# A change to a kernel

A Trainium2 kernel in raw Bass. Each change is traced through the code before it is run; then its result is given, and at the end why.

## The inputs

From the reference program:

~~~python
D_MODEL = 1024
BATCH = 1
SEQ = 512
DEPTH = 2
GRID_W = 64
CTX_LEN = 256
N_MIXERS = 4
N_PER_TYPE = tuple(len(range(m, DEPTH, N_MIXERS)) for m in range(N_MIXERS))
NORM_EPS = 1e-6
CHUNK = 64
HG_DK = 128
HG_HEADS = D_MODEL // HG_DK
HG_DV = D_MODEL // HG_HEADS
HG_WIDTH = HG_HEADS * HG_DK
AT_HD = 64
AT_HEADS = D_MODEL // AT_HD
AT_KV_HEADS = AT_HEADS // 4
AT_GROUP = AT_HEADS // AT_KV_HEADS
AT_Q_DIM = AT_HEADS * AT_HD
AT_KV_DIM = AT_KV_HEADS * AT_HD
AT_QKV_DIM = AT_Q_DIM + 2 * AT_KV_DIM
AT_WINDOW = 128
AT_BLOCK = 128
ROPE_BASE = 10000.0
AXIS_DIM = AT_HD // 2
RT_DK = 256
RT_HEADS = D_MODEL // RT_DK
RT_DV = 2 * RT_DK
RT_QK_DIM = RT_HEADS * RT_DK
RT_V_DIM = RT_HEADS * RT_DV
RT_IN_DIM = 2 * RT_QK_DIM + 2 * RT_V_DIM
RW_HEAD = 64
RW_HEADS = D_MODEL // RW_HEAD
RW_DECAY_LORA = max(32, int(round(1.8 * D_MODEL ** 0.5 / 32)) * 32)
RW_AAA_LORA = max(32, int(round(1.8 * D_MODEL ** 0.5 / 32)) * 32)
RW_GN_EPS = 64e-5
D_FF = 2816
F32 = jnp.float32
~~~

The reference program's inputs, by name, type and shape:

~~~text
x: float32 [1, 512, 1024]
c: float32 [1, 1024]
ctx: float32 [1, 256, 1024]
c_ctx: float32 [1024]
ada_w: float32 [2, 1024, 6144]
ada_b: float32 [2, 6144]
norm1_g: float32 [2, 1024]
norm2_g: float32 [2, 1024]
ffn_w_up: float32 [2, 1024, 5632]
ffn_conv_w: float32 [2, 3, 3, 2816]
ffn_conv_b: float32 [2, 2816]
ffn_w_down: float32 [2, 2816, 1024]
hg_w_in: float32 [1, 1024, 5120]
hg_lb_logits: float32 [3, 1024]
hg_norm_g: float32 [1, 128]
hg_w_out: float32 [1, 1024, 1024]
at_w_qkv: float32 [1, 1024, 1536]
at_b_qkv: float32 [1, 1536]
at_sink: float32 [1, 16]
at_w_out: float32 [1, 1024, 1024]
rt_w_in: float32 [0, 1024, 6144]
rt_decay_exp: float32 [0, 2, 4]
rt_w_out: float32 [0, 2048, 1024]
rw_mix: float32 [0, 6, 1024]
rw_w_rkv: float32 [0, 3, 1024, 1024]
rw_w0: float32 [0, 2, 1024]
rw_w1: float32 [0, 2, 1024, 64]
rw_w2: float32 [0, 2, 64, 1024]
rw_a0: float32 [0, 2, 1024]
rw_a1: float32 [0, 2, 1024, 64]
rw_a2: float32 [0, 2, 64, 1024]
rw_g1: float32 [0, 1024, 160]
rw_g2: float32 [0, 160, 1024]
rw_k_k: float32 [0, 1024]
rw_k_a: float32 [0, 1024]
rw_r_k: float32 [0, 16, 64]
rw_ln_w: float32 [0, 1024]
rw_ln_b: float32 [0, 1024]
rw_w_out: float32 [0, 1024, 1024]
final_norm_g: float32 [1024]
~~~

## The kernel

This version passes the check below. Parts that the changes do not touch are left out, as marked.

~~~python
from contextlib import ExitStack
import concourse.bass as bass
from concourse import mybir
F32 = mybir.dt.float32
F32R = mybir.dt.float32r
BF16 = mybir.dt.bfloat16
U8 = mybir.dt.uint8
ALU = mybir.AluOpType
ACT = mybir.ActivationFunctionType
AX = mybir.AxisListType
P = 128
D = 1024
KC = D // P
CTX, LAT = 256, 512
TOK = CTX + LAT
NCH = TOK // P
CCH = CTX // P
FF = 2816
FC = FF // P
GROUPS = (8, 8, 6)
HEADS = 8
GRID_H, GRID_W = LAT // 64, 64
EPS = 1e-6
LEVELS = 7
# ... lines 25 to 31 left out
T_HG, T_HGO = 0, 5 * HEADS
T_FF0 = T_HGO + KC
FF_TILES = 2 * FC + len(GROUPS) * KC
T_AT = T_FF0 + FF_TILES
T_ATO = T_AT + 12
T_FF1 = T_ATO + KC
# ... lines 38 to 43 stand in the diff
SMALL = {}
_at = 0
for _n, _w in (("c", 2 * KC), ("ada_b", 96), ("n1", 16), ("n2", 16), ("conv", 10 * (2 * FC + 1)),
# ... lines 47 to 49 left out
NSMALL = _at
class Tally:
    def __init__(self, base=0):
        self.n = base
    def add(self, n=1):
        self.n += n
        return self
    def now(self, back=0):
        return self.n - back
    def some(self, back=0):
        return self.n - back > 0
    def times(self, m, plus):
# ... lines 62 to 68 stand in the diff
            return scope.enter_context(nc.sbuf_tensor(name, shape, dt))
        def sem(name):
            return ctx.enter_context(nc.semaphore(name))
# ... lines 72 to 76 left out
        HH = sb("HH", [P, KC, TOK], F32R)
        HL = sb("HL", [P, KC, TOK], F32R)
        Y = sb("Y", [P, KC, TOK])
        with ExitStack() as s:
            WR = [sb(f"WR{i}", [P, KC, P], F32, s) for i in range(NB)]
        WL = [sb(f"WL{i}", [P, KC, P], F32R) for i in range(NB)]
        WH = [sb(f"WH{i}", [P, KC, P], F32R) for i in range(NB)]
# ... lines 84 to 90 stand in the diff
        sqrt_set = sb("sqrt_set", [P, 1])
        masks = sb("masks", [P, LEVELS + 1, P], U8)
        small = sb("small", [P, NSMALL])
        sig_c = sb("sig_c", [P, KC, 2])
        silu_w = sb("silu_w", [P, KC, 32])
        fold = sb("fold", [P, 2])
        ada = sb("ada", [P, 96, 2])
# ... lines 98 to 108 left out
        ada_b = part("ada_b")
# ... lines 110 to 114 left out
        with ExitStack() as s:
            AD0 = sb("AD0", [P, 4 * ADA_FIRST - 4, 2, 512], F32, s)
            row0 = sb("row0", [P, 512], F32, s)
        with ExitStack() as s:
# ... lines 119 to 125 left out
            RB = sb("RB", [P, TOK], F32, s)
# ... lines 127 to 130 left out
        with ExitStack() as s:
            GH = sb("GH", [P, max(GROUPS), TOK], F32R, s)
            GL = sb("GL", [P, max(GROUPS), TOK], F32R, s)
            UW = (GRID_H + 2) * (GRID_W + 2)
            UP = [sb(f"UP{i}", [P, UW + CTX + 2], F32, s) for i in range(2)]
            ACC = [sb(f"ACC{i}", [P, TOK], F32, s) for i in range(2)]
            row2 = sb("row2", [P, 512], F32, s)
        with ExitStack() as s:
            KH = [sb(f"KH{i}", [P, TOK], F32R, s) for i in range(2)]
            KO = [sb(f"KO{i}", [P, TOK], F32R, s) for i in range(2)]
            QH = [sb(f"QH{i}", [P, 4, LAT], F32R, s) for i in range(2)]
            QO = [sb(f"QO{i}", [P, 4, LAT], F32R, s) for i in range(2)]
# ... lines 143 to 155 left out
        SLOT = [ctx.enter_context(nc.psum_tensor(f"slot{i}", [P, 1024], F32)) for i in range(2)]
        MA = ctx.enter_context(nc.psum_tensor("MA", [P, 1024], F32))
        MB = ctx.enter_context(nc.psum_tensor("MB", [P, 1024], F32))
        LAT_SLOTS = [t[:, a:a + LAT] for t in (SLOT[0], SLOT[1], MA) for a in (0, 512)]
        NS = len(LAT_SLOTS)
# ... lines 161 to 178 stand in the diff
        sq_ready, sq_added = sem("sq_ready"), sem("sq_added")
        ss_ready, std_ready = sem("ss_ready"), sem("std_ready")
        rstd_ready, rstd_spread = sem("rstd_ready"), sem("rstd_spread")
        normed, hi_ready, lo_ready = sem("normed"), sem("hi_ready"), sem("lo_ready")
        dve_step = sem("dve_step")
        gate_sig = sem("gate_sig")
        level_ready, scores_done, scores_read = sem("level_ready"), sem("scores_done"), sem("scores_read")
        keys_ready, keys_mixed = sem("keys_ready"), sem("keys_mixed")
        v_turned, v_ready = sem("v_turned"), sem("v_ready")
        kq_final, k_turned, kt_ready = sem("kq_final"), sem("k_turned"), sem("kt_ready")
        kv_done, states_ready = sem("kv_done"), sem("states_ready")
        early_hi, early_lo = sem("early_hi"), sem("early_lo")
        o_done, o_squared, o_evac, y_ready = sem("o_done"), sem("o_squared"), sem("o_evac"), sem("y_ready")
        conv_done, gelu_done, g_hi, g_lo = sem("conv_done"), sem("gelu_done"), sem("g_hi"), sem("g_lo")
        taps_ready = sem("taps_ready")
        rope_sum, rope_hi, roped = sem("rope_sum"), sem("rope_hi"), sem("roped")
        nsink_ready, edge_ready = sem("nsink_ready"), sem("edge_ready")
        at_scores, row_max, probs_ready, probs_scaled = sem("at_scores"), sem("row_max"), sem("probs_ready"), sem("probs_scaled")
        sink_col, rden_ready = sem("sink_col"), sem("rden_ready")
# ... lines 198 to 205 stand in the diff
        def half(t, plane, s, which):
            return t[:, plane, :].rearrange("p (n two s) -> p n two s", two=2, s=s)[:, :, which, :]
# ... lines 208 to 216 left out
        UNITS = [(i, bi, r, half) for i in range(2) for bi in range(LAT // P) for r in range(4) for half in range(2)]
# ... lines 218 to 221 left out
        def chunks(u):
            return 2 + window(UNITS[u][1])[1]
        def fifths(u):
            return sum(1 for j in range(0, u, 4) if chunks(j) == 5)
# ... lines 226 to 247 stand in the diff
        @block.sync
        def _(sp):
            sp.dma_start(small[:, :], small_in).then_inc(small_in_done, 16)
            sp.dma_start(ident[:, :], ident_in).then_inc(ident_in_done, 16)
            sp.dma_start(X[:, :, :], x_in).then_inc(x_in_done, 16)
            for i in range(4):
                sp.dma_start(AR[i][:, :, :], ada_in[i].rearrange("p (f o) -> p f o", f=2)).then_inc(ada0_in[0], 16)
# ... lines 255 to 266 stand in the diff
                sp.dma_start(WR[t % NB][:, :, :], w_in[t]).then_inc(w_in_done[t % NB], 16)
                for _ in range(PIECES.get(t, 0)):
                    load_piece(n)
                    n += 1
                if t == T_AT + 2:
                    for s in range(2):
                        sp.wait_ge(evacuated[s], T_AT // 2)
                    sp.dma_start(rope[:, :, :], rope_in).then_inc(rope_done, 16)
                    sp.dma_start(rotm[:, :], rot_in).then_inc(rope_done, 16)
                    sp.dma_start(tri[:, :, :], tri_in).then_inc(rope_done, 16)
            for c in range(KC):
                sp.wait_ge(out_scaled, c + 1)
                sp.dma_start(out[:, c, :], Y[:, c, CTX:TOK]).then_inc(out_sent, 16)
            sp.wait_ge(out_sent, 16 * KC)
        @block.gpsimd
        def _(pool):
            def split_heads():
                pool.wait_ge(tile_done, T_HGO)
                for h in range(HEADS - 1):
                    pool.wait_ge(y_ready, h + 1)
                    pool.tensor_scalar(HH[:, h, :], Y[:, h, :], 1.0, 0.0, ALU.mult, ALU.add).then_inc(early_hi, 1)
                    pool.wait_ge(early_hi, h + 1)
                    pool.tensor_tensor(HL[:, h, :], Y[:, h, :], HH[:, h, :].bitcast(F32), ALU.subtract).then_inc(early_lo, 1)
            split_heads()
            def sink_columns():
                pool.wait_ge(nsink_ready, 1)
                for u in range(len(UNITS)):
# ... lines 294 to 297 left out
                    pool.tensor_scalar(PB[u % NPB][:, n * P:n * P + 1], nsink[:, hd:hd + 1], 1.0, 0.0, ALU.mult, ALU.add).then_inc(sink_col, 1)
# ... lines 299 to 302 left out
            def scaled_probs(u):
                n = chunks(u) * P
                pool.wait_ge(rden_ready, u + 1)
                pool.tensor_scalar(PB[u % NPB][:, 0:n], PB[u % NPB][:, 0:n], rden[u % 4][:, :], 1.0, ALU.mult, ALU.mult).then_inc(probs_scaled, 1)
            pool.wait_ge(tile_done, T_AT + 12)
            sink_columns()
        @block.tensor
# ... lines 310 to 316 stand in the diff
                assert tile.now() % 2 == s
                tile.add()
                pe.wait_ge(w_split, tile.now())
                if tile.some(2):
                    pe.wait_ge(evacuated[s], tile.half(2))
# ... lines 322 to 329 left out
            def both_halves(s, k, hi, lo, kn=KC):
                w = tile.now(1) if (tile.now(1)) % 2 == s else tile.now(2)
                for part, (wt, x) in enumerate(((WH, hi), (WH, lo), (WL, hi))):
                    for po, to, _ in spans(TOK):
                        last = mm(SLOT[s][:, po], wt[w % NB][:, k, :], x[:, k, to], start=(k == 0 and part == 0), stop=(k == kn - 1 and part == 2))
                if k == kn - 1:
                    last.then_inc(tile_done, 1)
# ... lines 337 to 366 left out
            def more_tiles(pairs, tokens, hi, lo, kn=KC):
                for _ in range(pairs):
                    full_tile(0, tokens, hi, lo, kn)
                    full_tile(1, tokens, hi, lo, kn)
            def ada_turn():
                pe.wait_ge(ada_copied, rows.now())
# ... lines 373 to 402 stand in the diff
                    last = mm(dst[:, c:c + 1], src[:, c * P:(c + 1) * P], ones[:, :], start=True, stop=True)
                last.then_inc(ss_ready, 1)
            def spread(first):
                pe.wait_ge(rstd_ready, stats.now())
# ... lines 407 to 409 left out
            def keep_busy(n):
                for _ in range(n):
                    mm(MA[:, 512:768], ident[:, :], small[:, 0:256], start=True, stop=True)
            def norm_pe(first, more=True):
                sums.add(KC - 1)
# ... lines 415 to 421 stand in the diff
                spread(first)
# ... lines 423 to 428 stand in the diff
                    if g == 0:
                        last = ada_products(lambda f: AR[k + f // 2][:, f % 2, :], k)
                    else:
                        last = ada_products(lambda f: AD0[:, 4 * g - 4 + k + f // 2, f % 2, :], k)
# ... lines 433 to 437 left out
                if g == ADA_FIRST - 2:
                    sums.add(KC - 1)
                    pe.wait_ge(sq_added, sums.now())
                    token_sums(SSQ, 0)
            pe.wait_ge(ada_ready, rows.now())
            spread(0)
            level, head, scored, mixed = Tally(), Tally(), Tally(), Tally()
            def level_scores(b, n):
# ... lines 446 to 456 left out
                for c in range(NCH):
                    for j in range(P // w):
                        i = 1 - j if n == LEVELS - 1 else j
                        at, to = c * P + i * w, c * P + j * w
# ... lines 461 to 468 left out
            def value_turn(b):
                for c in range(NCH):
                    last = turn(MB[:, chunk(c)], VT[:, c * P:(c + 1) * P], ident[:, :])
# ... lines 472 to 478 stand in the diff
                        pe.wait_ge(scores_read, scored.now())
                    for c in range(NCH):
                        last = turn(dst[:, chunk(c)], KK[b][:, plane, c * P:(c + 1) * P], ident[:, :])
                    last.then_inc(k_turned, 1)
                for n, (kt, dst, order) in enumerate(((RF, MB, FWD), (RB, MA, BWD))):
                    pe.wait_ge(kt_ready, head.times(2, n - 1))
# ... lines 485 to 488 left out
            def outputs(b):
                pe.wait_ge(states_ready, head.times(2, 0))
# ... lines 491 to 505 left out
            def head_step(b, parity, tail=True, project=True):
                def between(n):
                    if tail and n == 0:
                        key_value(1 - b)
                    if tail and n == 1:
                        outputs(1 - b)
                    if n == 2:
                        if tail:
                            head_sums()
                        level_scores(b, -1)
                    if n == 3:
                        if tail:
                            head_spread()
                        level_scores(b, 0)
                    if n == 4:
                        if tail:
                            pe.wait_ge(y_ready, head.now())
                        head.add()
                        value_turn(b)
                    if n >= 4:
# ... lines 526 to 535 stand in the diff
                        if n % 2 == 0:
                            begin_tile(s)
                        half_tile(s, n % 2, HH, HL, hg=True)
                    elif 2 <= n < HEADS + 1:
                        pe.wait_ge(early_lo, n - 1)
                        head_products(n - 2)
                    between(n)
            def head_products(k):
# ... lines 544 to 549 stand in the diff
                full_tile(j % 2, TOK, HH, HL, hg=True)
            head_step(0, 1, tail=False)
            for _ in range(3):
                head_step(1, 0)
                head_step(0, 1)
            for s in range(2):
                pe.wait_ge(evacuated[s], T_HGO // 2)
# ... lines 557 to 564 left out
            pe.wait_ge(lo_ready, parts.now())
# ... lines 566 to 568 left out
            def feed_forward():
                gated.add(2)
                for g, n in enumerate(GROUPS):
                    if g == 0:
# ... lines 573 to 579 stand in the diff
                        if k in (0, n - 1):
                            pe.wait_ge(g_lo, gated.now(k == 0))
# ... lines 582 to 592 stand in the diff
            vals = Tally(HEADS)
# ... lines 594 to 609 left out
            def at_scores_of(k):
                i, bi, r, _ = UNITS[2 * k]
# ... lines 612 to 623 left out
            def at_turn(u):
                _, bi, r, part = UNITS[u]
# ... lines 626 to 630 left out
                if chunks(u) == 5:
                    if u % 4 == 0 and fifths(u):
                        pe.wait_ge(last_ready, fifths(u))
                    at = (2 * (r % 2) + part) * P
                    last = turn(SLOT[1][:, at:at + P], PB[u % NPB][:, 4 * P:5 * P], ident[:, :])
                last.then_inc(p_turned, 1)
            def at_values(v, cs):
                i, bi, _, _ = UNITS[8 * v]
                first, n = window(bi)
                at = [0, 1] + [CCH + first + j for j in range(n)]
# ... lines 641 to 727 left out
        def _(act):
            go = nc.scalar.activation
            tile, squares, norms, stats = Tally(), Tally(), Tally(), Tally()
# ... lines 731 to 746 left out
            def skip_tiles(n):
                split_high(tile.now() + n - 1 + AHEAD)
                tile.add(n)
            def token_std(scale, first, src=MA):
                stats.add()
                act.wait_ge(ss_ready, stats.now())
                go(std6[:, first:NCH], src[:, first:NCH], ACT.Sqrt, bias=eps_t[:, :], scale=scale).then_inc(std_ready, 1)
            def square(c, t):
                if c >= 2:
                    act.wait_ge(sq_added, added.now() + max(1, c - 2))
                go(SQ[c % 2][:, t], X[:, c, t], ACT.Square).then_inc(sq_ready, 1)
            def norm_act(tokens, shift, tiles=None, early=False, ring=None):
# ... lines 759 to 776 left out
                for c in range(KC):
# ... lines 778 to 780 left out
                    act.wait_ge(normed, norms.now())
# ... lines 782 to 792 stand in the diff
                    go(HH[:, c, t], Y[:, c, t], ACT.Copy).then_inc(hi_ready, 1)
            head = Tally()
            def decays(b, plane, s):
                next_tile()
                go(FD[b][:, plane, :], SLOT[s][:, HG0:HG1], ACT.Sigmoid)
                go(KK[b][:, 1 - plane, :], SLOT[s][:, HG0:HG1], ACT.Sigmoid, scale=-1.0).then_inc(evacuated[s], 1)
            def query(s, h):
                next_tile()
                go(Q[:, :], SLOT[s][:, HG0:HG1], ACT.Copy, scale=oml[:, h:h + 1]).then_inc(evacuated[s], 1)
            mixes, scores = Tally(), Tally()
            def mix_keys(b, n):
# ... lines 804 to 807 left out
                if n or scores.some():
                    act.wait_ge(scores_done, scores.times(LEVELS + 1, n))
# ... lines 810 to 813 left out
            def values(s):
                next_tile()
                go(VT[:, :], SLOT[s][:, HG0:HG1], ACT.Copy).then_inc(evacuated[s], 1)
            def gate(s, h):
                next_tile()
                go(Y[:, h, :], SLOT[s][:, HG0:HG1], ACT.Sigmoid).then_inc(gate_sig, 1)
            def value_copy(b):
                act.wait_ge(v_turned, head.now())
                go(V[:, :], MB[:, PC0:PE0], ACT.Copy).then_inc(v_ready, 1)
            def key_copies():
                for n, (dst, src) in enumerate(((RF, MB), (RB, MA))):
                    act.wait_ge(k_turned, head.times(2, n - 1))
                    go(dst[:, :], src[:, PC0:PE0], ACT.Copy).then_inc(kt_ready, 1)
            def output_copies():
                act.wait_ge(o_done, head.now())
                go(RF[:, :], MB[:, PC0:PE0], ACT.Square).then_inc(o_squared, 1)
                go(V[:, :], MB[:, PC0:PE0], ACT.Copy, scale=hgn).then_inc(o_evac, 1)
            def head_step(b, parity, h, tail=True, project=True):
                s = parity
                mix_keys(b, 0)
                if project:
                    split_high(tile.now() + AHEAD)
                if tail:
                    key_copies()
                    output_copies()
                if project:
                    decays(1 - b, FORE, s)
                if tail:
                    token_std(1.0 / P, 0, MB)
                if project:
                    decays(1 - b, BACK, 1 - s)
                mix_keys(b, 1)
                head.add()
                value_copy(b)
                mix_keys(b, 2)
                if project:
                    query(s, h + 1)
                mix_keys(b, 3)
                mix_keys(b, 4)
                if project:
                    values(1 - s)
                mix_keys(b, 5)
                if project:
# ... lines 857 to 863 stand in the diff
            for c in range(KC):
                square(c, slice(0, TOK))
# ... lines 866 to 872 stand in the diff
            norm_act(TOK, SH1 * KC, early=True)
# ... lines 874 to 885 left out
            token_std(1.0 / P, 0, MB)
            act.wait_ge(y_ready, HEADS)
            mixer_hi(TOK, HEADS - 1)
# ... lines 889 to 895 stand in the diff
                        freed.add()
                        conv_n.add()
                        act.wait_ge(taps_ready, conv_n.now())
                        lat, cx = padded(UP[b])
                        go(lat[:, 1:1 + GRID_H, 1:1 + GRID_W], SLOT[0][:, PL0:PE0].rearrange("p (h w) -> p h w", w=GRID_W), ACT.Copy)
                        if tokens == TOK:
                            go(cx[:, 1:1 + CTX], SLOT[0][:, PC0:PL0], ACT.Copy)
                        t0 = TOK - tokens
# ... lines 904 to 924 stand in the diff
                def spread_out(b):
# ... lines 926 to 934 left out
                    grid, _ = padded(UP[b])
                    go(grid[:, 1:1 + GRID_H, 1:1 + GRID_W], u.rearrange("p (h w) -> p h w", w=GRID_W), ACT.Copy)
                    go(ACC[b][:, CTX:TOK], u, ACT.Identity, scale=cw[b][:, 4:5], bias=cw[b][:, 9:10]).then_inc(slot_free[f % NS], 1)
                    lat.add(2)
                    tile.add()
                def gate_chunk(i, b, back):
                    f = lat.now(1 + 2 * back)
                    act.wait_ge(conv_done, conv_n.now(back))
                    go(ACC[b][:, CTX:TOK], ACC[b][:, CTX:TOK], ACT.Gelu).then_inc(gelu_done, 1)
                    act.wait_ge(slot_free[f % NS], f // NS + 1)
                    go(GH[:, i, CTX:TOK], ACC[b][:, CTX:TOK], ACT.Copy).then_inc(g_hi, 1)
# ... lines 946 to 996 left out
            def at_copy(u):
                _, _, r, part = UNITS[u]
# ... lines 999 to 1026 left out
        def _(dve):
            tt, ts, stt, cp = nc.vector.tensor_tensor, nc.vector.tensor_scalar, nc.vector.scalar_tensor_tensor, nc.vector.tensor_copy
            tile, steps, rows, stats = Tally(), Tally(), Tally(), Tally()
# ... lines 1030 to 1057 left out
            tt(silu_w[:, :, 0:2], c_in, sig_c[:, :, :], ALU.mult).then_inc(silu_ready, 1)
# ... lines 1059 to 1062 left out
            link(tt(lbv[:, :], lbt[:, 0, :], lbt[:, 3, :], ALU.mult))
            link(ts(oml[:, :], lbv[:, :], -1.0, 1.0, ALU.mult, ALU.add))
            def ada_add(j):
# ... lines 1066 to 1071 stand in the diff
                    return
                dve.wait_ge(sq_ready, squares.now() + c + 1)
# ... lines 1074 to 1077 left out
            def token_rstd(first):
                stats.add()
                dve.wait_ge(std_ready, stats.now())
                nc.vector.reciprocal(rstd6[:, first:NCH], std6[:, first:NCH]).then_inc(rstd_ready, 1)
            dve.wait_ge(ident_in_done, 16)
            link(tt(fold[:, :], ident[:, 0:2], ident[:, 32:34], ALU.add))
            link(tt(fold[:, :], fold[:, :], ident[:, 64:66], ALU.add))
            tt(fold[:, :], fold[:, :], ident[:, 96:98], ALU.add).then_inc(fold_ready, 1)
# ... lines 1086 to 1092 left out
            def norm_dve(tokens, gain, scale, shift, early=False):
                t = slice(TOK - tokens, TOK)
# ... lines 1095 to 1100 stand in the diff
                dve.wait_ge(rstd_spread, stats.now())
                if scale is None:
                    for c in range(KC):
                        stt(Y[:, c, t], X[:, c, t], gain[:, c:c + 1], MB[:, PL0:PE0], ALU.mult, ALU.mult).then_inc(out_scaled, 1)
# ... lines 1105 to 1127 left out
            def mixer_lo(tokens, first=0):
                t = slice(TOK - tokens, TOK)
                for c in range(first, KC):
# ... lines 1131 to 1137 stand in the diff
                    dve.wait_ge(tile_done, tile.now())
# ... lines 1139 to 1145 stand in the diff
                    dve.wait_ge(tile_done, tile.now())
                    for po, to, v in spans(tokens):
                        last = stt(X[:, c, to], SLOT[c % 2][:, po], ada[:, gate + c, v:v + 1], X[:, c, to], ALU.mult, ALU.add)
# ... lines 1149 to 1154 stand in the diff
                tile.add(2)
                dve.wait_ge(evacuated[parity], tile.half())
                tile.add()
                dve.wait_ge(evacuated[1 - parity], tile.half())
# ... lines 1159 to 1207 left out
            def states(b):
                settle()
                for n, (st, plane, src, order) in enumerate(((SF, FORE, MB, FWD), (SB, BACK, MA, BWD))):
                    dve.wait_ge(kv_done, head.times(2, n - 1))
# ... lines 1212 to 1220 left out
            def head_out(h):
                dve.wait_ge(rstd_spread, stats.now())
                link(tt(V[:, :], V[:, :], MB[:, PC0:PE0], ALU.mult))
                y = Y[:, h:h + 1, :].rearrange("p o t -> p (o t)")
                tt(y, y, V[:, :], ALU.mult).then_inc(y_ready, 1)
            def gate(s, h):
                dve.wait_ge(gate_sig, gates.add().now())
# ... lines 1228 to 1234 stand in the diff
                if project:
                    split_low(first + 2)
# ... lines 1237 to 1242 stand in the diff
                take(LEVELS)
                for n in range(LEVELS):
                    merge_keys(b, n)
                    if tail and n == 0:
                        head_out(h - 1)
                    merge_queries(b, n, taken.now() + 1)
                    take(n)
# ... lines 1250 to 1257 stand in the diff
            dve.wait_ge(masks_in_done, 16)
            mark(cp(masks[:, :, :].rearrange("p n t -> p (n t)"), mask_stage))
# ... lines 1260 to 1276 stand in the diff
                t0 = TOK - tokens
                for b in range(2):
# ... lines 1279 to 1285 stand in the diff
                        dve.wait_ge(evacuated[0], tile.half())
                        conv_n.add()
                        cp(cw[1 - b][:, :], conv[:, i * 2 + (n0 + b + 1):i * 2 + (n0 + b + 1) + 1, :].rearrange("p o t -> p (o t)")).then_inc(taps_ready, 1)
                        lat, cx = padded(UP[b])
                        acc = ACC[b][:, CTX:TOK].rearrange("p (h w) -> p h w", w=GRID_W)
                        taps = [k for k in range(9) if k != 4]
                        dve.wait_ge(taps_ready, conv_n.now())
                        for j, k in enumerate(taps):
                            if tokens == TOK and j < 2:
                                o = 2 * j
                                mark(stt(ACC[b][:, 0:CTX], cx[:, o:o + CTX], cw[b][:, 3 + o:4 + o], ACC[b][:, 0:CTX], ALU.mult, ALU.add))
                            if j == 4:
                                split_low(tile.now() + AHEAD)
                            dy, dx = k // 3, k % 3
                            ins = stt(acc, lat[:, dy:dy + GRID_H, dx:dx + GRID_W], cw[b][:, k:k + 1], acc, ALU.mult, ALU.add)
                            if j < len(taps) - 1:
                                link(ins)
                            else:
                                ins.then_inc(conv_done, 1)
                        tile.add()
# ... lines 1306 to 1331 stand in the diff
                    nc.vector.memset(UP[b][:, :], 0.0).then_inc(g_lo, 1)
                def gate_mult(b, back):
# ... lines 1334 to 1336 left out
                    tt(ACC[b][:, CTX:TOK], ACC[b][:, CTX:TOK], LAT_SLOTS[f % NS], ALU.mult).then_inc(slot_free[f % NS], 1)
                def gate_low(i, b, back):
                    dve.wait_ge(g_hi, conv_n.now(back))
                    tt(GL[:, i, CTX:TOK], ACC[b][:, CTX:TOK], GH[:, i, CTX:TOK].bitcast(F32), ALU.subtract).then_inc(g_lo, 1)
                def convolve(n, i, n0):
# ... lines 1342 to 1348 left out
                    grid, _ = padded(UP[b])
# ... lines 1350 to 1410 left out
            def rope_low(n):
                i, j = n // 5, n % 5
                hi, lo = (KH[i][:, CTX:TOK], KO[i][:, CTX:TOK]) if j == 0 else (QH[i][:, j - 1, :], QO[i][:, j - 1, :])
# ... lines 1414 to 1428 left out
            def edges(bi):
                at = 5 if bi == 0 else 0
# ... lines 1431 to 1446 left out
            def at_evac(v):
                i, bi, _, _ = UNITS[8 * v]
# ... lines 1449 to 1471 left out
def kernel(**inputs):
# ... lines 1473 to 1496 left out
    def feed(layer):
        up, down = a["ffn_w_up"][layer], a["ffn_w_down"][layer]
        u, v = tiles(up[:, :FF]), tiles(up[:, FF:])
        out, at = [], 0
        for n in GROUPS:
# ... lines 1502 to 1504 left out
            at += n
        return out
    hg = tiles(a["hg_w_in"][0]).reshape(5, HEADS, P, KC, P)
# ... lines 1508 to 1514 stand in the diff
    order = [g * 4 + r for kt in range(2) for g in (2 * kt, 2 * kt + 1) for r in range(4)]
    packed = {
        "c": cc.reshape(KC, P, 2).transpose(1, 0, 2).reshape(P, 2 * KC),
# ... lines 1518 to 1523 left out
    small = np.concatenate([packed[n].astype(f, copy=False) for n in SMALL], axis=1)
    assert small.shape[1] == NSMALL
    i = np.arange(P)
    masks = np.zeros((P, LEVELS + 1, P), f)
# ... lines 1528 to 1532 left out
    row, col = (t // GRID_W).astype(f), (t % GRID_W).astype(f)
# ... lines 1534 to 1538 left out
    tri = np.zeros((P, 3, P), np.float32)
    tri[:, 0] = np.where(i[None] >= i[:, None], 0.0, -1e30)
    tri[:, 1] = np.where(i[None] <= i[:, None], 0.0, -1e30)
# ... lines 1542 to 1548 stand in the diff
    nc = bacc.Bacc("TRN2", target_bir_lowering=False, num_devices=1)
    aps = [nc.dram_tensor(f"in_{n}", v.shape, mybir.dt.from_np(v.dtype), kind="ExternalInput").ap() for n, v in arrays.items()]
# ... lines 1551 to 1555 left out
~~~

## The check

Each version is built for the chip and then run in the instruction-level simulator with its race detector on. The run must end, and the outputs must be finite and agree with the reference within bounds. A version can fail by a data race, a semaphore race, a deadlock, NaN or inf, wrong values, a read of memory that it has not written, or a refusal by the build. The simulator fills memory that was never written with NaN and refuses most reads of bytes that still belong to an earlier tile.

## Change 1, to the kernel above

~~~diff
--- before.py
+++ after.py
@@ -38,6 +38,8 @@
 TILES = T_FF1 + FF_TILES
 ADA_GROUPS = 24
 ADA_FIRST = 4
+MODS = 4 * (ADA_GROUPS - ADA_FIRST)
+FF_MODS = ((2,) * KC, (2,) * KC, (1, 1) + (0,) * (KC - 2))
 NB = 3
 AHEAD = 2
 SH1, SC1, G1, SH2, SC2, G2 = range(6)
@@ -62,7 +64,7 @@
         return m * self.n + plus
     def half(self, back=0, unit=1):
         return unit * ((self.n - back + 1) // 2)
-def trunk(nc, small_in, x_in, ada_in, w_in, ident_in, masks_in, rope_in, rot_in, tri_in, out):
+def trunk(nc, small_in, x_in, ada_in, adat_in, w_in, ident_in, masks_in, rope_in, rot_in, tri_in, out):
     ctx = ExitStack()
     with ctx:
         def sb(name, shape, dt=F32, scope=ctx):
@@ -84,7 +86,10 @@
         with ExitStack() as s:
             rope = sb("rope", [P, 2, LAT], F32, s)
             PB += [sb(f"PB{i}", [P, 5 * P + 1], F32, s) for i in range(3, 7)]
-        AR = [sb(f"ada_raw{i}", [P, 2, 512]) for i in range(4)]
+        with ExitStack() as s:
+            AR = [sb(f"ada_raw{i}", [P, 2, 512], F32, s) for i in range(4)]
+        AT = [sb(f"ada_turned{i}", [P, D]) for i in range(2)]
+        SILU = sb("silu", [P, 2, D])
         ident = sb("ident", [P, P])
         ones = sb("ones", [P, 1])
         eps_t = sb("eps_t", [P, 1])
@@ -161,18 +166,19 @@
         mask_stage = Y[:, 6:8, :].rearrange("p c t -> p (c t)")[:, 0:(LEVELS + 1) * P]
         SQ = [Y[:, 0, :], Y[:, 1, :]]
         SSQ = Y[:, 2, :]
+        UNREAD = Y[:, 7, 0:D // 2].bitcast(BF16)
         NT = [Y[:, 3, :], Y[:, 4, :]]
         small_in_done, x_in_done, rope_done = sem("small_in_done"), sem("x_in_done"), sem("rope_done")
         ident_in_done, masks_in_done = sem("ident_in_done"), sem("masks_in_done")
         ada0_in = [sem(f"ada0_in{i}") for i in range(ADA_FIRST)]
         ada0_used = sem("ada0_used")
         w_in_done = [sem(f"w_in_done{i}") for i in range(NB)]
-        piece_in = [sem(f"piece_in{i}") for i in range(4)]
+        piece_in = [sem(f"piece_in{i}") for i in range(2)]
         w_hi_done, w_split = sem("w_hi_done"), sem("w_split")
         tile_done = sem("tile_done")
         evacuated = [sem(f"evacuated{i}") for i in range(2)]
         slot_free = [sem(f"slot_free{i}") for i in range(NS)]
-        pair_used = sem("pair_used")
+        ada_made, silu_spread, silu_copied = sem("ada_made"), sem("silu_spread"), sem("silu_copied")
         sig_ready, silu_ready, lb_shifted = sem("sig_ready"), sem("silu_ready"), sem("lb_shifted")
         fold_ready = sem("fold_ready")
         ada_copied, ada_turned, ada_ready = sem("ada_copied"), sem("ada_turned"), sem("ada_ready")
@@ -198,8 +204,6 @@
         p_turned, pt_ready, last_ready, pv_done, at_out = sem("p_turned"), sem("pt_ready"), sem("last_ready"), sem("pv_done"), sem("at_out")
         out_scaled, out_sent = sem("out_scaled"), sem("out_sent")
         BACK, FORE = 0, 1
-        def ada_row(n):
-            return row0 if n < ADA_FIRST else RB if n < ADA_FIRST + HEADS else row2
         def of_level(t, at, tokens, s):
             whole = t[:, :, :]
             return bass.AP(whole.tensor, whole.offset + at, [list(whole.ap[0]), [2 * s, tokens // (2 * s)], [TOK + s, 2], [1, s]])
@@ -226,22 +230,23 @@
         def spans(layer_tokens):
             lat = (slice(PL0, PE0), slice(CTX, TOK), 0)
             return [(slice(PC0, PL0), slice(0, CTX), 1), lat] if layer_tokens == TOK else [lat]
+        def mod_tiles():
+            at = [t for h in range(HEADS - 1) for t in [5 * h + 6] * 2]
+            at += [T_HGO + j for j in (0, 0, 1, 1, 2, 3, 4, 5, 6, 7)]
+            t = T_FF0
+            for g, n in enumerate(GROUPS):
+                at += [t + 2 * i + 1 for i in range(n)]
+                t += 2 * n
+                at += [t + j for j in range(KC) for _ in range(FF_MODS[g][j])]
+                t += KC
+            assert len(at) == MODS
+            return at
         def pieces_after():
-            after, n, t = {}, 4 * ADA_FIRST, 5
-            for h in range(HEADS - 1):
-                after[t + 1], after[t + 2] = 2, 2
-                t += 5
-            after[t + 1], after[t + 2] = 2, 2
-            t = T_FF0 + 4
-            for g, chunks in enumerate(GROUPS):
-                for j in range(2 * chunks - 4 * (g == 0)):
-                    after[t + j] = 1
-                t += 2 * chunks - 4 * (g == 0)
-                if g < 2:
-                    for j in range(2, 6):
-                        after[t + j] = 1
-                t += KC
-            assert n + sum(after.values()) == 4 * ADA_GROUPS
+            after, at, last = {}, mod_tiles(), 0
+            for i, t in enumerate(at):
+                x = t + 2 if i >= 2 and at[i - 2] >= t - 1 else t + 1
+                assert x >= last
+                after[x], last = after.get(x, 0) + 1, x
             return after
         PIECES = pieces_after()
         block = ctx.enter_context(nc.Block())
@@ -255,12 +260,11 @@
             for g in range(1, ADA_FIRST):
                 sp.dma_start(AD0[:, 4 * g - 4:4 * g, :, :], ada_in[4 * g:4 * g + 4].rearrange("n p (f o) -> p n f o", f=2)).then_inc(ada0_in[g], 16)
             sp.dma_start(mask_stage, masks_in).then_inc(masks_in_done, 16)
-            n = 4 * ADA_FIRST
+            n = 0
             def load_piece(n):
-                i = n - 4 * ADA_FIRST
-                if i >= 4:
-                    sp.wait_ge(pair_used, i // 2 - 1)
-                sp.dma_start(AR[i % 4][:, :, :], ada_in[n].rearrange("p (f o) -> p f o", f=2)).then_inc(piece_in[i % 4], 16)
+                if n >= 2:
+                    sp.wait_ge(ada_made, 2 * (n - 1))
+                sp.dma_start(AT[n % 2][:, :], adat_in[n]).then_inc(piece_in[n % 2], 16)
             for t in range(TILES):
                 if t >= NB:
                     sp.wait_ge(tile_done, t - NB + 1)
@@ -310,7 +314,7 @@
         def _(pe):
             mm = nc.tensor.matmul
             turn = nc.tensor.transpose
-            tile, rows, pieces, stats, sums, parts = Tally(), Tally(), Tally(), Tally(), Tally(), Tally()
+            tile, rows, stats, sums, parts = Tally(), Tally(), Tally(), Tally(), Tally()
             def chunk(c):
                 return slice(PC0 + c * P, PC0 + (c + 1) * P)
             def begin_tile(s):
@@ -373,30 +377,13 @@
                 if rows.some(1):
                     pe.wait_ge(ada_ready, rows.now(1))
                 for m in range(4):
-                    last = mm(MB[:, 512 + 2 * m:514 + 2 * m], ada_row(rows.now(1))[:, m * P:(m + 1) * P], fold[:, :], start=True, stop=True)
+                    last = mm(MB[:, 512 + 2 * m:514 + 2 * m], row0[:, m * P:(m + 1) * P], fold[:, :], start=True, stop=True)
                 last.then_inc(ada_turned, 1)
             def ada_products(src, k):
                 for f in range(4):
                     c = 2 * k + f
                     last = mm(MB[32 * f:32 * f + 32, 0:512], silu_w[:, c, :], src(f), start=(k == 0), stop=(k == 2))
                 return last
-            def ada_pair(k):
-                i = pieces.now()
-                pieces.add(2)
-                for j in range(i, i + 2):
-                    pe.wait_ge(piece_in[j % 4], 16 * (j // 4 + 1))
-                ada_products(lambda f: AR[(i + f // 2) % 4][:, f % 2, :], k).then_inc(pair_used, 1)
-                if k == 2:
-                    rows.add()
-            def ada_tiles(trips, tokens, hi, lo, kn=KC):
-                for _ in range(trips):
-                    for j in range(4):
-                        begin_tile(j % 2)
-                        for k in range(kn):
-                            both_halves(j % 2, k, hi, lo, kn)
-                            if j % 2 and k == 3:
-                                ada_pair(j - 1)
-                    ada_turn()
             def token_sums(src, first, dst=MA):
                 stats.add()
                 for c in range(first, NCH):
@@ -415,7 +402,6 @@
                 if more:
                     keep_busy(6)
                 pe.wait_ge(sq_added, sums.now())
-                pe.wait_ge(ada_ready, rows.now())
                 token_sums(SSQ, first)
                 if more:
                     keep_busy(1)
@@ -423,6 +409,11 @@
                 if more:
                     keep_busy(7)
             pe.wait_ge(silu_ready, 1)
+            pe.wait_ge(ident_in_done, 16)
+            for v in range(2):
+                for c in range(KC):
+                    last = mm(SLOT[v][:, c * P:(c + 1) * P], silu_w[:, c, v:v + 1].to_broadcast([P, P]), ident[:, :], start=True, stop=True)
+                last.then_inc(silu_spread, 1)
             for g in range(ADA_FIRST):
                 pe.wait_ge(ada0_in[g], 16 if g else 64)
                 for k in (0, 2):
@@ -472,7 +463,6 @@
                 last.then_inc(v_turned, 1)
             def key_value(b):
                 pe.wait_ge(kq_final, head.now())
-                pe.wait_ge(ada_ready, rows.now())
                 pe.wait_ge(v_ready, head.now())
                 for plane, dst in ((0, MB), (1, MA)):
                     if dst is MA:
@@ -526,10 +516,6 @@
                         level_scores(b, n - 3)
                     if n == 5:
                         pe.wait_ge(v_ready, head.now())
-                    if n in (6, 8):
-                        ada_pair(n - 6)
-                    if n == 9:
-                        ada_turn()
                 for n in range(10):
                     if project:
                         s = (parity + n // 2) % 2
@@ -544,6 +530,7 @@
                 for s in range(2):
                     for half in range(2):
                         products(s, half, k, HH, HL)
+            pe.wait_ge(silu_copied, 2)
             first_tiles(TOK, hg=True)
             third_tile(TOK, hg=True)
             for j in range(3, 5):
@@ -573,7 +560,7 @@
                         first_tiles(TOK)
                         third_tile(TOK)
                         full_tile(1, TOK, HH, HL)
-                    ada_tiles(n // 2 - (g == 0), TOK, HH, HL)
+                    more_tiles(n - 2 * (g == 0), TOK, HH, HL)
                     gated.add(n)
                     begin_tile(0)
                     for k in range(n):
@@ -582,11 +569,7 @@
                         for half in range(2):
                             products(0, half, k, GH, GL, n)
                     full_tile(1, TOK, GH, GL, n)
-                    if g < 2:
-                        ada_tiles(1, TOK, GH, GL, n)
-                        more_tiles(1, TOK, GH, GL, n)
-                    else:
-                        more_tiles(KC // 2 - 1, TOK, GH, GL, n)
+                    more_tiles(KC // 2 - 1, TOK, GH, GL, n)
             norm_pe(0)
             feed_forward()
             norm_pe(0)
@@ -782,11 +765,6 @@
                     for _, to, v in spans(tokens):
                         last = go(HH[:, c, to], NT[c % 2][:, to], ACT.Identity, bias=ada[:, shift + c, v:v + 1])
                     last.then_inc(hi_ready, 1)
-            def ada_copy():
-                rows.add()
-                act.wait_ge(pair_used, rows.times(2, -2 * ADA_FIRST))
-                go(ada_row(rows.now(1))[:, 0:512], MB[:, 0:512], ACT.Copy).then_inc(ada_copied, 1)
-            rows = Tally(ADA_FIRST)
             def mixer_hi(tokens, first=0):
                 t = slice(TOK - tokens, TOK)
                 for c in range(first, KC):
@@ -857,7 +835,6 @@
                     split_high(tile.now() + AHEAD)
                 mix_keys(b, 6)
                 scores.add()
-                ada_copy()
                 if project:
                     gate(s, h + 1)
             act.wait_ge(x_in_done, 16)
@@ -866,7 +843,11 @@
             added.add(KC - 1)
             for g in range(ADA_FIRST):
                 act.wait_ge(ada0_used, g + 1)
-                go(ada_row(g)[:, :], MB[:, 0:512], ACT.Copy).then_inc(ada_copied, 1)
+                go(row0[:, :], MB[:, 0:512], ACT.Copy).then_inc(ada_copied, 1)
+                if g == 0:
+                    for v in range(2):
+                        act.wait_ge(silu_spread, v + 1)
+                        go(SILU[:, v, :], SLOT[v][:, :], ACT.Copy).then_inc(silu_copied, 1)
                 if g == ADA_FIRST - 2:
                     token_std(1.0 / D, 0)
             split_high(1)
@@ -889,7 +870,7 @@
             tile.add(KC)
             def feed_forward(tokens):
                 freed.add(2)
-                def body(i, adds):
+                def body(i):
                     for b in range(2):
                         next_tile()
                         act.wait_ge(g_lo, freed.now(1))
@@ -904,21 +885,17 @@
                         go(ACC[b][:, t0:TOK], SLOT[0][:, PE0 - tokens:PE0], ACT.Identity, scale=cw[b][:, 4:5], bias=cw[b][:, 9:10]).then_inc(evacuated[0], 1)
                         split_high(tile.now() + AHEAD)
                         tile.add()
-                        if b == 1 and adds:
-                            ada_copy()
                         act.wait_ge(conv_done, conv_n.now())
                         go(ACC[b][:, t0:TOK], ACC[b][:, t0:TOK], ACT.Gelu).then_inc(gelu_done, 1)
                         act.wait_ge(evacuated[1], tile.half())
                         go(GH[:, i * 2 + b:i * 2 + b + 1, t0:TOK].rearrange("p o t -> p (o t)"), ACC[b][:, t0:TOK], ACT.Copy).then_inc(g_hi, 1)
                 for g, n in enumerate(GROUPS):
                     for i in range(n // 2):
-                        body(i, int(i >= int(g == 0)))
+                        body(i)
                     if g == len(GROUPS) - 1:
                         tile.add(KC)
                         continue
-                    skip_tiles(6)
-                    ada_copy()
-                    skip_tiles(2)
+                    skip_tiles(KC)
             def lat_feed_forward():
                 freed.add(2)
                 lat = Tally()
@@ -1066,6 +1043,23 @@
                 dve.wait_ge(ada_turned, rows.now())
                 tt(ada[:, j:j + 4, :], MB[:, 512:520].rearrange("p (m v) -> p m v", v=2),
                    ada_b[:, j:j + 4].unsqueeze(2).to_broadcast([P, 4, 2]), ALU.add).then_inc(ada_ready, 1)
+            mods = Tally()
+            def modulation(n=1):
+                for _ in range(n):
+                    i = mods.now()
+                    mods.add()
+                    j = 4 * ADA_FIRST + i
+                    if i == 0:
+                        dve.wait_ge(silu_copied, 2)
+                    dve.wait_ge(piece_in[i % 2], 16 * (i // 2 + 1))
+                    for v in range(2):
+                        if i + v:
+                            dve.wait_ge(ada_made, 2 * i + v)
+                        nc.vector.tensor_tensor_reduce(UNREAD, AT[i % 2][:, :], SILU[:, v, :], 1.0, ada_b[:, j:j + 1],
+                                                       ALU.mult, ALU.add, ada[:, j, v:v + 1]).then_inc(ada_made, 1)
+            def modulated():
+                if mods.now():
+                    dve.wait_ge(ada_made, 2 * mods.now())
             def add_square(c, tokens):
                 t = slice(TOK - tokens, TOK)
                 if c == 0:
@@ -1095,6 +1089,7 @@
                 squares.add(KC)
                 if scale is not None:
                     dve.wait_ge(ada_ready, rows.now())
+                    modulated()
                     link(stt(coef[:, :, :], ada[:, scale:scale + KC, :], 1.0, gain.unsqueeze(2).to_broadcast([P, KC, 2]), ALU.add, ALU.mult))
                 if not early:
                     token_rstd((TOK - tokens) // P)
@@ -1131,7 +1126,8 @@
                     his.add()
                     dve.wait_ge(hi_ready, his.now())
                     tt(HL[:, c, t], Y[:, c, t], HH[:, c, t].bitcast(F32), ALU.subtract).then_inc(lo_ready, 1)
-            def residual(tokens, gate):
+            def residual(tokens, gate, adds):
+                modulated()
                 for c in range(KC):
                     split_low(tile.now() + AHEAD)
                     tile.add()
@@ -1139,7 +1135,9 @@
                     for po, to, v in spans(tokens):
                         last = stt(X[:, c, to], SLOT[c % 2][:, po], ada[:, gate + c, v:v + 1], X[:, c, to], ALU.mult, ALU.add)
                     last.then_inc(evacuated[c % 2], 1)
-            def last_residual(tokens, gate):
+                    modulation(adds[c])
+            def last_residual(tokens, gate, adds=(0,) * KC):
+                modulated()
                 for c in range(KC):
                     split_low(tile.now() + AHEAD)
                     tile.add()
@@ -1149,6 +1147,7 @@
                     last.then_inc(evacuated[c % 2], 1)
                     if c > 0:
                         add_square(c - 1, tokens)
+                    modulation(adds[c])
                 add_square(KC - 1, tokens)
             head, level = Tally(), Tally()
             def forget(b, parity, h):
@@ -1228,7 +1227,7 @@
                 y = Y[:, h:h + 1, :].rearrange("p o t -> p (o t)")
                 tt(y, y, SLOT[s][:, HG0:HG1], ALU.mult).then_inc(evacuated[s], 1)
             gates = Tally()
-            def head_step(b, parity, h, j0, tail=True, project=True):
+            def head_step(b, parity, h, tail=True, project=True):
                 forget(b, parity, h)
                 first = tile.now()
                 decayed_queries(b)
@@ -1237,6 +1236,8 @@
                 if tail:
                     states(1 - b)
                 diagonal(b)
+                if project:
+                    modulation(2)
                 if tail:
                     token_rstd(0)
                 head.add()
@@ -1250,8 +1251,6 @@
                     merge_totals(b, n)
                     if project and n in (0, 2, 3, 4):
                         split_low(first + (3 if n == 0 else n + 2))
-                rows.add()
-                ada_add(j0)
                 if project:
                     gate(parity, h + 1)
             norm_dve(TOK, norm_g[0][:, 0, :], SC1 * KC, SH1 * KC, early=True)
@@ -1260,17 +1259,16 @@
             link(nc.vector.memset(PS[:, :], 0.0))
             split_low(6)
             gate(0, 0)
-            j0 = 4 * ADA_FIRST
-            head_step(0, 1, 0, j0, tail=False)
+            head_step(0, 1, 0, tail=False)
             for i in range(3):
-                head_step(1, 0, i * 2 + 1, i * 8 + (j0 + 4))
-                head_step(0, 1, i * 2 + 2, i * 8 + (j0 + 8))
-            head_step(1, 0, 7, j0 + 28, project=False)
+                head_step(1, 0, i * 2 + 1)
+                head_step(0, 1, i * 2 + 2)
+            head_step(1, 0, 7, project=False)
             states(1)
             token_rstd(0)
             head_out(7)
             mixer_lo(TOK, HEADS - 1)
-            last_residual(TOK, G1 * KC)
+            last_residual(TOK, G1 * KC, (2, 2) + (1,) * (KC - 2))
             norm_dve(TOK, norm_g[1][:, 0, :], SC2 * KC, SH2 * KC)
             conv_n = Tally()
             def feed_forward(tokens):
@@ -1279,7 +1277,7 @@
                     nc.vector.memset(UP[b][:, :], 0.0).then_inc(g_lo, 1)
                 n0 = 0
                 cp(cw[0][:, :], conv[:, 0, :]).then_inc(taps_ready, 1)
-                def body(i, adds, col=None):
+                def body(i, last):
                     for b in range(2):
                         split_low(tile.now() + AHEAD)
                         tile.add()
@@ -1306,26 +1304,18 @@
                         dve.wait_ge(gelu_done, conv_n.now())
                         dve.wait_ge(tile_done, tile.now())
                         tt(ACC[b][:, t0:TOK], ACC[b][:, t0:TOK], SLOT[1][:, PE0 - tokens:PE0], ALU.mult).then_inc(evacuated[1], 1)
-                        if b == 1 and adds:
-                            rows.add()
-                            ada_add(col)
+                        if not (last and b == 1):
+                            modulation()
                         dve.wait_ge(g_hi, conv_n.now())
                         tt(GL[:, i * 2 + b:i * 2 + b + 1, t0:TOK].rearrange("p o t -> p (o t)"), ACC[b][:, t0:TOK],
                            GH[:, i * 2 + b:i * 2 + b + 1, t0:TOK].rearrange("p o t -> p (o t)").bitcast(F32), ALU.subtract).then_inc(g_lo, 1)
-                group = 12
+                        if last and b == 1:
+                            modulation()
                 for g, n in enumerate(GROUPS):
-                    peel = int(g == 0)
-                    if peel:
-                        body(0, False)
-                    for i in range(peel, n // 2):
-                        body(i, True, 4 * group + 4 * (i - peel))
-                    group += n // 2 - peel
+                    for i in range(n // 2):
+                        body(i, i == n // 2 - 1)
                     n0 += n
-                    (residual if g < len(GROUPS) - 1 else last_residual)(tokens, G2 * KC)
-                    if g < 2:
-                        rows.add()
-                        ada_add(4 * group)
-                        group += 1
+                    (residual if g < len(GROUPS) - 1 else last_residual)(tokens, G2 * KC, FF_MODS[g])
             def lat_feed_forward():
                 lat = Tally()
                 for b in range(2):
@@ -1508,7 +1498,8 @@
     hg = hg[[3, 4, 0, 1, 2]].transpose(1, 0, 2, 3, 4).reshape(5 * HEADS, P, KC, P)
     w = np.concatenate([hg, tiles(a["hg_w_out"][0])] + feed(0) + [tiles(wq[:, at_cols]), tiles(a["at_w_out"][0][perm])] + feed(1))
     assert w.shape[0] == TILES, (w.shape, TILES)
-    ada = a["ada_w"].reshape(2, 4, 2, P, 12, 512).transpose(0, 4, 1, 3, 2, 5).reshape(96, P, 1024)
+    ada = a["ada_w"].reshape(2, 4, 2, P, 12, 512).transpose(0, 4, 1, 3, 2, 5).reshape(96, P, 1024)[:4 * ADA_FIRST]
+    adat = a["ada_w"].transpose(0, 2, 1).reshape(96, P, D)[4 * ADA_FIRST:]
     taps = np.concatenate([a["ffn_conv_w"].reshape(2, 9, FC, P), a["ffn_conv_b"].reshape(2, 1, FC, P)], axis=1)
     taps = taps.transpose(3, 0, 2, 1).reshape(P, 2 * FC * 10)
     cc = np.stack([a["c"][0], a["c_ctx"]], axis=1)
@@ -1542,7 +1533,7 @@
     tri[:, 2] = np.eye(P)
     tri = tri.astype(ml_dtypes.bfloat16)
     arrays = {
-        "small": small, "x": x, "ada": ada, "w": w, "ident": np.eye(P, dtype=f), "masks": masks.reshape(P, -1),
+        "small": small, "x": x, "ada": ada, "adat": adat, "w": w, "ident": np.eye(P, dtype=f), "masks": masks.reshape(P, -1),
         "rope": rope, "rot": rot, "tri": tri,
     }
     arrays = {k: np.ascontiguousarray(v) for k, v in arrays.items()}
~~~

### Trace

1. Hunks in order.
- Constants: `MODS` = 4*(24-4) = 80, and `FF_MODS`.
- `trunk` gains `adat_in`. `AR` moves into a closed scope, followed by `AT` (2 x 4 KiB) and `SILU` (8 KiB).
- `UNREAD` is a bf16 view of `Y[:, 7, 0:512]`.
- Semaphores: `piece_in` shrinks to 2, `pair_used` goes, `ada_made`, `silu_spread`, `silu_copied` arrive.
- `ada_row` is removed; `mod_tiles` is added and `pieces_after` is rewritten.
- SP: `load_piece` fills `AT`.
- PE: `ada_pair`, `ada_tiles` and the in-loop turns go, with two `ada_ready` waits; silu spread matmuls go into `SLOT`.
- ACT: `ada_copy` goes and the `SILU` copy comes.
- DVE: `modulation`, `modulated`, and calls in heads, residuals and FF bodies.
- Host: `ada` is cut to 16 pieces and `adat` holds 80.

2. Space. The old `AR` was 4 x 4096 = 16384 bytes. The new scope closes and `AT` + `SILU` take 8192 + 8192 = 16384 bytes. Growth is zero. `rope` and PB3..6 (4096 + 4 x 2564 = 14352) lie over the same start, as before. Semaphores: three added, three removed.

3. Does `SILU` overwrite `AR[2]`, `AR[3]` while PE reads them? ACT copies after `act.wait_ge(ada0_used, g + 1)` with g = 0. The increment line is among those left out; the same count already guards the ACT read of the products in `MB`, so both k = 0 and k = 2 products are complete. `AT[0]` is first loaded at SP tile 7, behind `tile_done` >= 5; tile 0 follows all row products on PE.

4. Silu spread. Stationary is `silu_w[:, c, v:v+1].to_broadcast([P, P])`, moving is `ident`: out[m, n] = silu[n of chunk c] on every m. Each output is 512 bytes, four to a bank, and no accumulation spans matmuls, so `start=True` clearing bits harms nothing. Operands are fp32 in SBUF and the output is in PSUM. PE waits on `silu_ready` and `ident_in_done` first. ACT waits `silu_spread` 1 and 2, so its bank reads follow the writes of that slot. The next PE write of `SLOT` is behind `pe.wait_ge(silu_copied, 2)`, before `first_tiles`.

5. Values. `adat` = transpose(0,2,1).reshape(96, P, D)[16:], so piece i row p is output column (16+i)*128+p, over d. `SILU` index is c*128+n, and `c` is packed with d = c*128+p. Both match. `j = 4 * ADA_FIRST + i` and `ada_b[:, j:j+1]` as the initial value give the bias once. v = 0, 1 selects the same pair as `silu_w[:, :, 0:2]`.

6. Operand legality of `tensor_tensor_reduce`: in0 and in1 are [P,1024] fp32 in SBUF, both from partition 0, output is [P,1024] bf16, pointer scalar is [P,1], accumulator is a [P,1] fp32 column. The bf16 output is never read; the sum goes to fp32 `ada`. The Trainium skill does not give the builder signature, so a small doubt remains.

7. Counts. Heads 0..6 with `project` give 14. T_HGO residual: 2+2+6 = 10, total 24. Bodies: 8+8+6 = 22. `FF_MODS`: 16+16+2 = 34. Sum is 80, equal to `MODS`.

8. Are columns ready when read? `G1` is columns 16..23, i = 0..7, done in heads 0..3. `SH2`, `SC2` are 24..39, i = 8..23, done by the T_HGO residual. `G2` is 40..47, i = 24..31, exactly the eight mods of FF group 0, including the one after the last `GL`. `residual` opens with `modulated()`, waiting 2*32 = 64. Layer 1 columns are i = 32..79, all before attention norm. ACT's shift reads follow `normed`, which DVE issues after `modulated()` in `norm_dve`.

9. `AT` reuse. Load n waits `ada_made` >= 2*(n-1), meaning mods 0..n-2 are complete; n = 2 waits 2, n = 79 waits 156. The buffer's previous user is n-2. DVE waits `piece_in[i%2]` >= 16*(i//2+1), with one DMA in flight per semaphore, since load n cannot start before mod n-2 consumed its own. No mixed count is possible.

10. Deadlock? SP at tile x issues weight x, then pieces. Mod i at tile t needs x <= t+2, whose weight wait is `tile_done` >= t, i.e. tiles through t-1: already done. While SP is blocked on mod i-2 at tile t', DVE may need weight t'+2 for splitting. If at[i-2] = t, x = t'+2; if t-1, x = t'+3; if t-2 or less, x >= t'+3. Real numbers: i = 14, 15 -> 41; 16, 17 -> 43; 18, 19 -> 44; 20 -> 45. At 43, piece 16 needs mod 14 (tile 40), with weights to 43 already issued. Group 0 end: gate tile 63, residual first tile 64: i = 32 -> 65, i = 33 -> 66, i = 34, 35 -> 67. Piece 33 at 66 needs mod 31, which follows `GL` and so ACT's `g_hi`. Every wait is met from earlier work.

11. Head-step placement: `modulation(2)` at h has pieces loaded at 5h+7, needing `tile_done` >= 5h+5, i.e. the current head's own tiles. The previous head's mods free the buffers. This closes.

12. Is `Y[:, 7]` free for `UNREAD`? First occupant: `mask_stage` covers Y6 and 256 columns of Y7; DVE copies `masks` before the heads, in a `mark`ed instruction, and the `link` of the `PS` memset right after it waits for that copy. Second: ACT `gate(s, 7)` writes Y7 in head_step h = 6, for tile 39. Is mod 13 before it? PE cannot finish tile 39 without its low split by DVE. `split_low(6)` before h = 0 fits first = 5h+5, so h = 6 gives first = 35; the pre-mod split reaches 37, and 39 is split in the merge loop at n = 2, after `modulation(2)`. The body of `forget` is partly left out, so that offset is inferred. Head 7 has no mods.

13. After the heads, ACT `mixer_hi` reads Y7 for HH. DVE `mixer_lo` waits `hi_ready` for chunk 7 before `last_residual` writes `UNREAD`. `SQ`, `SSQ`, `NT` are Y0..Y4, apart from Y7. The pool reads only h <= 6. Successive `UNREAD` writes are chained by `ada_made`.

14. Removed PE waits. In `key_value`, `ada_ready` guarded `MB` after the row turn; no row work remains there, and `v_ready` covers ACT's read of `MB`. In `norm_pe` the sums go to `MA`; the four initial rows still have `pe.wait_ge(ada_ready, rows.now())` before `spread(0)`. Removed ACT waits on `pair_used` guarded only the row copy. `more_tiles(n - 2 * (g == 0))` gives 6, 8, 6 pairs, equal to the old 4-tile trips; group ends give 1+1+6 = 8 tiles.

15. `rope` load over `AT`: it waits both `evacuated` >= 58. The last mod is at c = 1 of group 2, before later DVE evacuations. Closed.

16. Weighing: no fault was found. The riskiest new access is the `UNREAD` write over `Y[:, 7]` against ACT's gate for head 7, closed by tile 39's low split following `modulation(2)`. Residual doubts are that offset and the builder's handling of the reduce. The forecast is that the version will pass.

Verdict before the run: it passes the check (chance of passing: 80 in 100).

### Result

The version passed the check.

## Why change 1 passed

A near version failed with a data race:

~~~text
RaceCondition: Single-core race (core 0)
WRITE(Y) without proper synchronization with prior op WRITE(Y) which is DVE instruction #77, but this WRITE is only synchronized with DVE instructions through #73.
Prior Instruction I-13688 : DVE TENSOR_TENSOR_REDUCE wait:S[piece_in0]>=16 out=[dt.bfloat16@Y_set+10752:[[12288, 128], [1, 1024]], dt.float32@ada_set+32:[[192, 128], [1, 1]]] in=[dt.float32@ada_turned0_set:[[1024, 128], [1, 1024]], dt.float32@silu_set:[[2048, 128], [1, 1024]], dt.float32@small_set+32:[[655, 128], [1, 1]], 1] isa_opcode=174 verify=True op_name=TENSOR_TENSOR_REDUCE rd1_en=True subdim=0 shape=CustomDveShape.TTSS imm2=0.0 row=1 perf_max=0 stateful=False 
[cut]
~~~

From that version to this one:

~~~diff
--- before.py
+++ after.py
@@ -1054,4 +1054,6 @@
                     dve.wait_ge(piece_in[i % 2], 16 * (i // 2 + 1))
                     for v in range(2):
+                        if i + v:
+                            dve.wait_ge(ada_made, 2 * i + v)
                         nc.vector.tensor_tensor_reduce(UNREAD, AT[i % 2][:, :], SILU[:, v, :], 1.0, ada_b[:, j:j + 1],
                                                        ALU.mult, ALU.add, ada[:, j, v:v + 1]).then_inc(ada_made, 1)
~~~

Every reduce in `modulation` writes the same scratch: `UNREAD = Y[:, 7, 0:D // 2].bitcast(BF16)`. Nothing reads it, but two such writes in a row are two writes to the same bytes. The checker wants a semaphore between them even on one engine. `if i + v:` with `dve.wait_ge(ada_made, 2 * i + v)` gives that: before reduce (i, v) exactly 2i + v reduces have gone before, so the wait is met only when all of them have completed.

The near version lacks just those two lines. Its message names the prior write as a TENSOR_TENSOR_REDUCE at `Y_set+10752`. In bf16 elements that is 5376 fp32 elements, 7 x 768, the start of `Y[:, 7]`. `S[piece_in0]>=16` and `ada_set+32` (column 16, v = 0) make it i = 0, v = 0. The later write is cut off; likely it is the v = 1 reduce. It was synchronized with DVE only through #73, while the prior write is #77.

The deciding rule comes from the message: a second write needs proper synchronization with the first. The Trainium skill says the DRAIN does not make a same-engine read-after-write safe, but does not settle two writes to bytes nobody reads. Harm on a chip without the wait is not run.

The trace in hindsight. The forecast was right. Step 13 decided it: "Successive `UNREAD` writes are chained by `ada_made`", though it ranked below the head 7 gate. Recounted and sound: 80 modulations, load waits 2 and 156, pieces at 41, 43, 44, 45, 65, 66, 67, and 58 for each `evacuated`. Step 12's "at n = 2" is a guess: `split_low` is left out, PE needs `w_split` 40 for tile 39, and n = 2 passes 39, n = 3 passes 40; both follow `modulation(2)`. Step 3's increment of `ada0_used` is also unprinted. Step 15 leans on DVE issue order. The pass settles step 6's doubt about how the builder takes the reduce.

To carry over. When a repeated DVE instruction must write an output nobody reads, check that its writes to that shared scratch are ordered by a completion wait or an explicit drain, even when all sit on that one engine, and count the wait for the first, second and later trips.
